# A change to a kernel

A Trainium2 kernel in raw Bass. Each change is traced through the code before it is run; then its result is given, and at the end why.

## The inputs

From the reference program:

~~~python
D_MODEL = 1024
BATCH = 1
SEQ = 256
DEPTH = 1
N_META = 16
EPS = 1e-6
N_BRANCH = 4
POOL_WINDOWS = (2, 4, 8, 16)
POOL_GROUP = 64
POOL_W = POOL_GROUP * 4
MLA_HEADS = 8
QK_NOPE = 64
QK_ROPE = 32
V_DIM = 64
Q_RANK = 256
KV_RANK = 128
ROPE_THETA = 10000.0
MLA_W = MLA_HEADS * V_DIM
Q_BLOCK = 128
CONF_W = 256
CONF_K = 31
SC_W = 256
SC_K = 3
IN_SPLITS = (POOL_W, POOL_W,
             Q_RANK, KV_RANK, QK_ROPE, MLA_W,
             2 * CONF_W, CONF_W,
             3 * SC_W, SC_W,
             N_BRANCH * D_MODEL)
IN_W = sum(IN_SPLITS)
DEPTH_2 = 2
N_MIXERS = 4
HEAD_DIM = 128
CHUNK = 64
GLA_HEADS = 4
GLA_DK = D_MODEL // 2 // GLA_HEADS
GLA_DV = D_MODEL // GLA_HEADS
GLA_GATE_RANK = 16
GLA_GATE_NORMALIZER = 16.0
GLA_COLS = (GLA_HEADS * GLA_DK, GLA_HEADS * GLA_DK, GLA_HEADS * GLA_DV, GLA_HEADS * GLA_DV, GLA_GATE_RANK)
MOBA_HEADS = D_MODEL // HEAD_DIM
MOBA_BLOCK = 256
MOBA_TOPK = 3
MOBA_QCHUNK = 16
MOBA_COLS = (D_MODEL, D_MODEL, D_MODEL)
def setup_inputs(seed=0):
    out = dict(first_inputs(seed))
    for name, value in second_inputs(seed + 1).items():
        if name != "x":
            out[name + "_2"] = value
    return out
def setup_inputs(seed=0):
    import zlib
    import numpy as np
    out = dict(_drawn_inputs(seed))
    spreads = {}
    factors = {'gate_bias': 8.0,
     'q_norm_g': 8.0,
     'kv_norm_g': 7.212,
     'conf_dw_b': 4.417,
     'conf_ln_g': 9.215,
     'conf_ln_b': 20.518,
     'gla_b_gk_2': 8.0,
     'gla_norm_g_2': 26.012,
     'pool_scale': 6.572}
    for name, (base, spread) in spreads.items():
        noise = np.random.default_rng([zlib.crc32(name.encode()), seed]).standard_normal(out[name].shape)
        drawn = base * np.exp(spread * noise) if base else spread * noise
        out[name] = __import__('jax').numpy.asarray(drawn.astype(out[name].dtype))
    for name, factor in factors.items():
        out[name] = (out[name] * factor).astype(out[name].dtype)
    return out
~~~

## The kernel

This version passes the check below. Parts that the changes do not touch are left out, as marked.

~~~python
from contextlib import ExitStack
import numpy as np
import concourse.bass as bass
import concourse.mybir as mybir
F32 = mybir.dt.float32
F32R = mybir.dt.float32r
I32 = mybir.dt.int32
ALU = mybir.AluOpType
ACT = mybir.ActivationFunctionType
AX = mybir.AxisListType
P = 128
ROWS, META, DM = 256, 16, 1024
KEYS = ROWS + META
TILES, KC = ROWS // P, DM // P
# ... lines 15 to 18 left out
SLOT, RING, LEAD, TAIL = 1024, 9, 6, (5, 8)
HEADS, NOPE, ROPE, VD = 8, 64, 32, 64
QK = NOPE + ROPE
CONF_K, SC_K = 31, 3
GLA_H, DK, DV, CH = 4, 128, 256, 64
NCH = ROWS // CH
FFN = 2816
FCH = FFN // P
LAST_H = FFN // 256 - 1
# ... lines 28 to 40 left out
FIRST, COUNT, TOTAL = {}, {}, 0
for _name, _n in STAGES:
    FIRST[_name], COUNT[_name] = TOTAL, _n
    TOTAL += _n
OUTS = ["z%d" % _i for _i in range(13)]
# ... lines 46 to 60 left out
OUT = {_n: _i for _i, _n in enumerate(OUTS)}
# ... lines 62 to 79 left out
TURNED = [(0, 0, 4), (0, 4, 4), (1, 0, 2), (1, 2, 2), (1, 4, 4)]
# ... lines 81 to 122 left out
class Slot:
    def __init__(self, at, index):
        self.at, self.index = at, index
    def ring(self):
        return self.at % RING
def slots(first, count):
    for j in range(count):
# ... lines 130 to 136 stand in the diff
        def place(name, cols, dt=F32):
            cols = [cols] if isinstance(cols, int) else list(cols)
            t = nc.alloc_sbuf_tensor_at(name, [P] + cols, dt, offset=cursor[0])
            cursor[0] += (int(np.prod(cols)) * 4 + 63) // 64 * 64
            return t
        ring_at = cursor[0]
        staged = place("staged", [RING, SLOT])
        cursor[0] = ring_at
        w_lo = place("w_lo", [RING, SLOT], F32R)
        w_hi = place("w_hi", [RING, SLOT], F32R)
        const = place("const", CONST_N)
        vec_rows = place("vec_rows", P)
# ... lines 149 to 160 stand in the diff
        norm_end = cursor[0]
        cursor[0] = norm_at
        pool_a = place("pool_a", [2, KEYS])
        pool_b = place("pool_b", [2, KEYS])
        pooled = place("pooled", [2, ROWS])
# ... lines 166 to 173 stand in the diff
        stats = place("stats", [2, 4, 6])
        half_pi = place("half_pi", 1)
        neg_max = place("neg_max", [2, 2])
# ... lines 177 to 188 left out
        cursor[0] = conv_at
        u_mla = place("u_mla", [4, ROWS])
        assert cursor[0] == conv_end
# ... lines 192 to 195 left out
        cursor[0] = gates_at
# ... lines 197 to 200 left out
        cursor[0] = gates_end
# ... lines 202 to 211 left out
        cursor[0] = early
# ... lines 213 to 218 left out
        cursor[0] = pool_at
# ... lines 220 to 223 left out
        cursor[0] = max(cursor[0], early_end)
# ... lines 225 to 228 left out
        cursor[0] = sc_at
# ... lines 230 to 241 left out
        cursor[0] = mid
        scores = place("scores", [2, S0 + S1])
        probs = place("probs", [2, S0 + S1])
        probsT = place("probsT", [2, 3 * P])
        metaT = place("metaT", [2, ROWS])
        cursor[0] = max(cursor[0], mid_end)
        end1 = cursor[0]
        mixed_at = region + 192
        cursor[0] = mixed_at
# ... lines 251 to 253 left out
        cursor[0] = mixed_at
        gq = place("gq", [GLA_H, ROWS])
        gk = place("gk", [GLA_H, ROWS])
        la = place("la", [GLA_H, ROWS])
        la_e = place("la_e", [GLA_H, ROWS])
        gla_dead = cursor[0]
        gk_low = place("gk_low", ROWS)
        e_cum = place("e_cum", [GLA_H, ROWS])
        state_at = cursor[0]
        reset = place("reset", [GLA_H, ROWS])
        e_inv = place("e_inv", [GLA_H, ROWS])
        e_end = place("e_end", [GLA_H, ROWS])
        state_end = cursor[0]
        cursor[0] = state_at
        state = place("state", [GLA_H, NCH - 1, DV])
        assert cursor[0] == state_end
        qd = place("qd", [GLA_H, ROWS])
        ki = place("ki", [GLA_H, ROWS])
        ke = place("ke", [GLA_H, ROWS])
        ke_rows = place("ke_rows", [GLA_H * TILES, P])
# ... lines 274 to 279 stand in the diff
        o_lo = place("o_lo", [KC, ROWS], F32R)
        assert cursor[0] <= gla_dead
        cursor[0] = mixed_at
        h_hi = place("h_hi", [FCH, ROWS], F32R)
# ... lines 284 to 290 left out
        cursor[0] = mixed_at
        mo_hi = place("mo_hi", [KC, ROWS], F32R)
        mo_lo = place("mo_lo", [KC, ROWS], F32R)
# ... lines 294 to 306 left out
        m_rows, meta_h = flat_gates[0:META, 0:DM], flat_gates[0:META, DM:2 * DM]
# ... lines 308 to 312 left out
        acc = ctx.enter_context(nc.psum_tensor("acc", [P, 2, 2, 512], F32))
        misc = ctx.enter_context(nc.psum_tensor("misc", [P, 4, 512], F32))
        def sem(name):
            return ctx.enter_context(nc.semaphore(name))
        landed = [sem("landed%d" % i) for i in range(RING)]
        rounded, split, weights_used = sem("rounded"), sem("split"), sem("weights_used")
        evacuated = [sem("evacuated%d" % i) for i in range(2)]
        bank_full = [sem("bank_full%d" % i) for i in range(4)]
        bank_read = [sem("bank_read%d" % i) for i in range(4)]
        dve_chain, act_chain, pool_chain = sem("dve_chain"), sem("act_chain"), sem("pool_chain")
# ... lines 323 to 329 stand in the diff
            "mq_roped", "norm_loaded", "normed0", "normed1", "o_gated", "o_rounded", "o_ssq", "pool_loaded",
            "pool_rounded", "pool_split", "pooled_ready", "pos_loaded", "probs_ready", "q_roped", "q_spread",
            "qd_ready", "rstd0", "sc_ready", "sc_rounded", "sc_split", "sc_u", "ssq0",
# ... lines 333 to 338 left out
        def cst(name, n, rows=slice(0, P)):
            return const[rows, CONST[name]:CONST[name] + n]
        ident, ones = cst("ident", P), cst("ones", P)
        def pair(name):
            return OUT[name] % 2
        def await_out(eng, name):
            eng.wait_ge(evacuated[OUT[name] % 2], OUT[name] // 2 + 1)
        def bank(name):
            return misc[:, BANK[name] % 4, :]
# ... lines 348 to 355 left out
        def slot_done(eng, stage, index):
            eng.wait_ge(weights_used, FIRST[stage] + index + 1)
        block = ctx.enter_context(nc.Block())
        @block.sync
        def _(sp):
            def slot_free(sl):
                if sl.at >= RING:
                    sp.wait_ge(weights_used, sl.at + 1 - RING)
            def load(sl, src, cols=None):
# ... lines 365 to 370 left out
                sp.dma_start(dst, src).then_inc(landed[sl.ring()], 16)
# ... lines 372 to 381 left out
            sp.dma_start(x[:, 0, :], d["x"][0, 0:P, :]).then_inc(s["x_loaded"], 16)
            sp.dma_start(m_rows, d["meta_tokens"]).then_inc(s["meta_loaded"], 16)
            sp.dma_start(x[:, 1, :], d["x"][0, P:ROWS, :]).then_inc(s["x1_loaded"], 16)
            sp.dma_start(const[:, 0:2 * P], d["constants"][:, 0:2 * P]).then_inc(s["const_loaded"], 16)
            def vec_row(name, n, loaded):
# ... lines 387 to 389 left out
                sp.dma_start(vec_rows[VEC[name]:VEC[name] + n, :], flat).then_inc(loaded, 16)
# ... lines 391 to 399 left out
            sp.dma_start(const[:, 2 * P:], d["constants"][:, 2 * P:]).then_inc(s["tables_loaded"], 16)
            ukv = d["w_ukv"][0].rearrange("p (h e) -> p h e", h=HEADS)
            for i in range(2):
                sp.dma_start(w_ukv[:, i * HEADS * NOPE:(i + 1) * HEADS * NOPE].rearrange("p (h e) -> p h e", h=HEADS),
                             ukv[:, :, i * NOPE:(i + 1) * NOPE]).then_inc(s["mla_loaded"], 16)
            sp.dma_start(pos_i, d["positions_2"][0].partition_broadcast(32)).then_inc(s["pos_loaded"], 16)
            z_slots(4, 8)
            sp.wait_ge(s["cleared"], 3)
            for g in range(4):
                r = slice(g % 2 * 64, g % 2 * 64 + 64)
                sp.dma_start(w_pool[r, g // 2, r], d["pool_w"][0, g]).then_inc(s["pool_loaded"], 16)
            z_slots(8, 10)
            for c in range(2):
                uq = d["w_uq"][0][c * P:c * P + P, :].rearrange("p (h e) -> p h e", h=HEADS)
                for i, (c0, e0, e1) in enumerate(((0, NOPE, QK), (HEADS * ROPE, 0, NOPE))):
                    sp.dma_start(w_uq[:, c, c0:c0 + HEADS * (e1 - e0)].rearrange("p (h e) -> p h e", h=HEADS),
# ... lines 416 to 423 stand in the diff
            sp.wait_ge(weights_used, 23)
            sp.dma_start(gain[:], d["post_norm_g"][0].partition_broadcast(P)).then_inc(s["gain_loaded"], 16)
            for before, b in (("sc", "pool"), ("pool", "conf"), ("conf", "mla")):
# ... lines 427 to 429 left out
                    gates_half(b, h)
            for sl in slots(FIRST["y_mla"], 4):
                load(sl, k_half(d["w_out_mla"][0], 0, sl.index * 256))
# ... lines 433 to 438 stand in the diff
            by_columns("gla_k", gla, 512)
            by_rows("gla_v1", gla, 1536)
            by_rows("gla_g", gla, 2048)
            by_rows("gla_out", d["gla_w_out_2"][0])
            for layer in range(2):
                gu = d["ffn_w_gu_2"][layer]
                for sl in slots(FIRST["gu%d" % layer], COUNT["gu%d" % layer]):
# ... lines 446 to 453 left out
                for sl in slots(FIRST["down%d" % layer], COUNT["down%d" % layer]):
# ... lines 455 to 462 left out
            sp.wait_ge(s["x_ready0"], 10)
            sp.dma_start(out[0, 0:P, :], x[:, 0, :]).then_inc(s["stored"], 16)
            for hf in range(2):
                sp.wait_ge(s["x_ready1"], 9 + hf)
                cols = slice(hf * 512, hf * 512 + 512)
                rows = P if hf == 0 else P // 2
                sp.dma_start(out[0, P:P + rows, cols], x[0:rows, 1, cols]).then_inc(s["stored"], 16)
            sp.wait_ge(s["stored"], 64)
        @block.tensor
        def _(pe):
# ... lines 473 to 476 left out
            def ready(sl):
                pe.wait_ge(split, sl.at + 1)
# ... lines 479 to 482 left out
            def t_slot(sl, p, half, mv_hi, mv_lo, kcs=4, last=True, halves=2, first=True):
# ... lines 484 to 486 left out
                lo = w_lo[:, sl.ring(), :].rearrange("p (c n) -> p c n", c=4)
# ... lines 488 to 494 left out
            def t_stage(first, count, out0, mv_hi, mv_lo, halves=2):
                for sl in slots(first, count):
                    o = out0 + sl.index // 2
                    if sl.index % 2 == 0 and o >= 2:
                        pe.wait_ge(evacuated[o % 2], o // 2)
                    t_slot(sl, o % 2, sl.index % 2, mv_hi, mv_lo, halves=halves,
                           first=sl.index % 2 == 0, last=sl.index % 2 == 1)
            def wide_slot(sl, p, half):
                ready(sl)
                hi = w_hi[:, sl.ring(), :].rearrange("p (c n) -> p c n", c=4)
                lo = w_lo[:, sl.ring(), :].rearrange("p (c n) -> p c n", c=4)
                for b in range(2):
                    for c in range(4):
                        k = half * 4 + c
                        cols = slice(b * P, b * P + P)
                        def with_both():
# ... lines 511 to 517 stand in the diff
                        else:
                            with_high()
                            mm = with_both()
                mm.then_inc(weights_used, 1)
# ... lines 522 to 527 left out
            def first_slots(turn):
                for half in range(2):
                    sl = Slot(half, half)
                    ring = sl.ring()
                    hi = w_hi[:, ring, :].rearrange("p (c n) -> p c n", c=4)
                    lo = w_lo[:, ring, :].rearrange("p (c n) -> p c n", c=4)
# ... lines 534 to 554 left out
            def n_first(stage, name, tag):
# ... lines 556 to 558 left out
                for t in range(TILES):
                    rows = slice(t * P, t * P + P)
                    for part in range(2):
                        for j in range(2):
# ... lines 563 to 567 left out
                            for q in (2 * j, 2 * j + 1):
# ... lines 569 to 578 left out
                                for c in range(2):
                                    k, cols = q * 2 + c, slice(c * 512, c * 512 + 512)
                                    dst = acc[:, pair(name), t, :]
                                    if part == 0:
# ... lines 583 to 589 stand in the diff
            def n_slots(stage, names, st_hi, st_lo, lo=0, hi=None):
                for i in range(lo, COUNT[stage] if hi is None else hi):
                    sl = Slot(FIRST[stage] + i, i)
# ... lines 593 to 596 left out
                    for c in range(2):
                        cols = slice(c * 512, c * 512 + 512)
                        for t in range(TILES):
                            rows = slice(t * P, t * P + P)
                            k = q * 2 + c
                            mm = exact(acc[:, pair(name), t, :], st_hi[:, k, rows], st_lo[:, k, rows],
                                         w_hi[:, sl.ring(), cols], w_lo[:, sl.ring(), cols],
                                         start=k == 0, stop=k == KC - 1)
                    mm.then_inc(weights_used, 1)
            def n_product(stage, tag, st_hi, st_lo, chunks_ready):
                names = [stage + "0", stage + "1"]
                def quarter(i, t):
                    q, name = i % 4, names[i // 4]
                    sl = Slot(FIRST[stage] + i, i)
                    rows = slice(t * P, t * P + P)
# ... lines 612 to 634 left out
            def open_bank(name):
                u = BANK[name]
                if u >= 4:
                    pe.wait_ge(bank_read[u % 4], u // 4)
                return misc[:, u % 4, :]
# ... lines 640 to 644 left out
            def turn_rows(tag, u):
                t, lo, n = TURNED[u]
                b = open_bank("%s_%d" % (tag, u))
                pe.wait_ge(s["x_ready%d" % t], 2 * (int(tag[1]) - 1) + lo // 4 + 1)
# ... lines 649 to 660 stand in the diff
            keep_awake(open_bank("x0_0"), 3)
            pe.wait_ge(s["rstd0"], 1)
            keep_awake(open_bank("x0_0"), 1)
            def turn_x0(c):
                if c % 4 == 0:
                    pe.wait_ge(s["normed%d" % (c // 4)], 3)
                b = open_bank("x0_%d" % c)
                cols = slice(c * P, c * P + P)
                pe.transpose(b[:, 0:META], meta_h[:, cols], ident[0:META, 0:META])
                for t in range(TILES):
                    tr = pe.transpose(b[:, META + t * P:META + t * P + P], y[:, t, cols], ident)
# ... lines 672 to 674 left out
            def z(lo, hi, meta=True):
                t_stage(lo, hi - lo, lo // 2, x_hi if meta else xm_hi, x_lo if meta else xm_lo)
# ... lines 677 to 722 left out
            def y_slot(b, i, u_hi, u_lo):
# ... lines 724 to 726 left out
                lo = w_lo[:, sl.ring(), :].rearrange("p (c n) -> p c n", c=2)
# ... lines 728 to 774 left out
            def mla_heads(j):
# ... lines 776 to 790 left out
                mm.then_inc(s["heads_done"], 1)
# ... lines 792 to 807 left out
            def y_mla(i, first, last):
# ... lines 809 to 813 left out
                lo = w_lo[:, sl.ring(), :].rearrange("p (c n) -> p c n", c=4)
                for c in range(first, last):
                    if i == 0:
                        pe.wait_ge(s["u_mla_split"], c + 1)
                    for b in range(2):
                        cols = slice(b * P, b * P + P)
                        mm = exact(acc[:, pair("y_mla%d" % i), b, 0:ROWS], hi[:, c, cols], lo[:, c, cols],
# ... lines 821 to 829 left out
            y_mla(2, 0, 4)
            y_mla(3, 0, 4)
            n_product("w_o", "x1", m_hi, m_lo, lambda q: pe.wait_ge(s["m_split"], q + 1))
            n_first("gla_v0", "gla_v0", "x1")
# ... lines 834 to 839 stand in the diff
                for i in range(2):
                    c = 2 * j + i
                    mm = pe.matmul(b[:, i * ROWS:(i + 1) * ROWS], w_gk[96:P, c * DK:(c + 1) * DK], gk_low[96:P, :],
                                   start=True, stop=True)
                filled(mm, "la%d" % j)
            t_stage(FIRST["gla_k"], 4, OUT["gla_k0"], xt_hi, xt_lo)
            n_slots("gla_v1", ["gla_v1"], xt_hi, xt_lo)
            pe.wait_ge(s["qd_ready"], 1)
            pe.wait_ge(s["ki_ready"], 1)
            for j in range(2):
                b = open_bank("sg%d" % j)
                for i in range(4):
                    hd, t = 2 * j + i // 2, i % 2
                    for c in range(2):
                        rows = slice(t * P + c * CH, t * P + c * CH + CH)
                        mm = pe.matmul(b[c * CH:c * CH + CH, i * CH:(i + 1) * CH], ki[:, hd, rows], qd[:, hd, rows],
# ... lines 856 to 884 left out
            pe.wait_ge(s["intra_ready"], 2)
# ... lines 886 to 917 left out
            n_slots("gla_g", ["gla_g0", "gla_g1"], xt_hi, xt_lo, 7, 8)
# ... lines 919 to 922 left out
            n_product("gla_out", "x2", o_hi, o_lo, gated_ready)
            def swiglu(layer):
                tag = "gu%d" % layer
                n_first(tag, "gate%d_rows" % layer, "x2" if layer == 0 else "x4")
                wide_stage(FIRST[tag] + 4, 2, OUT["up%d_0" % layer])
                await_out(pe, "gate%d_rows" % layer)
                for g in range(2):
                    b = open_bank("gt%d_%d" % (layer, g))
                    for c in range(2):
                        for t in range(TILES):
                            tr = pe.transpose(b[:, c * ROWS + t * P:c * ROWS + t * P + P],
# ... lines 934 to 940 stand in the diff
                    sl = Slot(FIRST[tag] + k, k)
                    rows = slice(t * P, t * P + P)
                    pieces = [(hf * 512, acc[:, pair(names[hf]), t, :])]
                    if layer == 1 and t == 1 and hf == 1:
                        pieces = [(512, acc[:, pair(names[1]), 1, 0:256]), (768, bank("last")[:, 0:256])]
                        pieces = [pieces[i] for i in parts]
                    for c0, dst in pieces:
                        cols = slice(c0, c0 + dst.shape[-1])
                        mm = exact(dst, h_hi[:, k, rows], h_lo[:, k, rows],
                                   w_hi[:, sl.ring(), cols], w_lo[:, sl.ring(), cols], start=k == 0, stop=k == FCH - 1)
                    return mm
                def down_ready(k):
                    if k % 2 == 0:
                        pe.wait_ge(s["h_split"], layer * FCH // 2 + k // 2 + 1)
# ... lines 955 to 1039 left out
        def _(act):
# ... lines 1041 to 1046 left out
            def round_slots(upto):
                for at in range(begun[0], min(upto, TOTAL)):
                    k = at % RING
                    act.wait_ge(landed[k], (at // RING + 1) * 16)
# ... lines 1051 to 1053 left out
                    nc.scalar.copy(hi, raw).then_inc(rounded, 1)
# ... lines 1055 to 1057 left out
            def copy_out(dst, src, name, func=ACT.Copy, **kw):
                nc.scalar.activation(dst, src, func, **kw).then_inc(evacuated[OUT[name] % 2], 1)
# ... lines 1060 to 1064 left out
            act.wait_ge(s["cleared"], 1)
            nc.scalar.activation(y[:, 0, :], x[:, 0, :], ACT.Square, accum_out=ssq[:, 0:1])
            act.wait_ge(s["meta_loaded"], 16)
            nc.scalar.activation(meta_h, m_rows, ACT.Square, accum_out=ssq[0:META, 1:2]).then_inc(s["ssq0"], 1)
# ... lines 1069 to 1073 left out
            await_read(act, "vec_g")
# ... lines 1075 to 1081 left out
            for sl in slots(0, COUNT["z"]):
# ... lines 1083 to 1097 left out
                elif what in ("sc_c", "sc_x"):
                    lo = META - SC_K + 1
# ... lines 1100 to 1108 left out
                if what == "sc_gate":
                    act.wait_ge(s["trig_args"], 1)
                    act.wait_ge(s["cleared"], 4)
# ... lines 1112 to 1115 left out
                    nc.scalar.copy(q_rope, bank("uq0")).then_inc(read_sem("uq0"), 1)
# ... lines 1117 to 1122 left out
                    for j in range(HEADS // 2):
                        await_full(act, "kn%d" % j)
                        nc.scalar.copy(kT[0:NOPE, 2 * j, :], bank("kn%d" % j)[0:NOPE, 0:KEYS])
                        nc.scalar.copy(kT[0:NOPE, 2 * j + 1, :], bank("kn%d" % j)[NOPE:P, 0:KEYS]).then_inc(read_sem("kn%d" % j), 1)
                    act.wait_ge(s["cleared"], 5)
                    for i, n in enumerate((META, P, P)):
                        await_full(act, "vt%d" % i)
                        nc.scalar.copy(vt[0:n, i, :], bank("vt%d" % i)[0:n, :]).then_inc(read_sem("vt%d" % i), 1)
                if sl.at == 23:
                    act.wait_ge(s["sc_u"], 1)
                    nc.scalar.copy(u_sc_hi[:], sc_acc[:]).then_inc(s["sc_rounded"], 1)
                if sl.at == 25:
                    await_read(act, "pool")
                    nc.scalar.copy(u_pool_hi[:], pool_gate[:]).then_inc(s["pool_rounded"], 1)
# ... lines 1137 to 1153 left out
            for before, b in (("sc", "pool"), ("pool", "conf")):
                for h in range(2):
                    lead(Slot(FIRST["y_%s%d" % (before, h)], 0))
                    stage = "gate_%s%d" % (b, h)
                    for sl in slots(FIRST[stage], 4):
# ... lines 1159 to 1170 left out
                        if stage == "gate_conf1" and sl.index == 1:
                            act.wait_ge(s["conf_u"], 1)
                            nc.scalar.copy(u_conf_hi[:], conv[:]).then_inc(s["conf_rounded"], 1)
            def mla_probsT(i):
                await_full(act, "pt%d" % i)
                nc.scalar.copy(probsT[:, i % 2, :], bank("pt%d" % i)[:, 0:3 * P]).then_inc(read_sem("pt%d" % i), 1)
                await_full(act, "pm%d" % i)
                nc.scalar.copy(metaT[0:META, i % 2, :], bank("pm%d" % i)[0:META, 0:ROWS]).then_inc(read_sem("pm%d" % i), 1)
            def mla_u_hi(i):
                await_out(act, "heads%d" % i)
                nc.scalar.copy(u_mla_hi[:, i, :], u_mla[:, i, :]).then_inc(s["u_mla_rounded"], 1)
# ... lines 1182 to 1211 left out
            for i in range(4):
# ... lines 1213 to 1216 left out
                nc.scalar.copy(halves(m_hi, i), halves(m, i)).then_inc(s["m_rounded"], 1)
            junk = m[:].rearrange("p c r -> p (c r)")
            def squares(t, hf):
                k = 2 * t + hf
                return nc.scalar.activation(junk[:, k * 512:(k + 1) * 512], acc[:, pair("w_o%d" % hf), t, :], ACT.Square,
                                            accum_out=ssq[:, k:k + 1])
            for sl in slots(FIRST["w_o"], 8):
                if sl.index < 6:
                    lead(sl)
            for hf in range(2):
                act.wait_ge(s["tail_part"], PARTS["w_o"] + hf + 1)
                act.wait_ge(s["m_split"], 4)
                squares(0, hf).then_inc(s["wo_ssq"], 1)
            slot_done(act, "w_o", 3)
            squares(1, 0).then_inc(s["wo_ssq"], 1)
            def round_rows(tag, u):
# ... lines 1233 to 1239 stand in the diff
            def after_tail(stage, tag):
                last = FIRST[stage] + COUNT[stage] - 1
                round_rows(tag, 0)
                if stage == "w_o":
                    slot_done(act, "w_o", 7)
# ... lines 1245 to 1251 left out
            def rows_out(dst, name, stage):
                slot_done(act, stage, 3)
                copy_out(dst, acc[:, pair(name), :, :], name)
            after_tail("w_o", "x1")
# ... lines 1256 to 1295 left out
            def round_gated(hf):
                for j in (2 * hf, 2 * hf + 1):
                    await_full(act, "ot%d" % j)
                    nc.scalar.copy(halves(o_hi, j), bank("ot%d" % j).rearrange("p (c r) -> p c r", c=2)).then_inc(s["o_rounded"], 1)
            for sl in slots(FIRST["gla_g"], 8):
                lead(sl)
                if sl.index == 0:
                    act.wait_ge(s["zeroed"], 2)
                    for j in range(2):
# ... lines 1305 to 1307 left out
                        nc.scalar.copy(intra[CH:P, 4 * j:4 * j + 4, CH:P], b[CH:P]).then_inc(read_sem("sg%d" % j), 1)
# ... lines 1309 to 1324 left out
                if sl.index % 4 == 3:
# ... lines 1326 to 1329 left out
                    else:
                        nc.scalar.activation(gg[:, :, 512:768], acc[:, pair("gla_g1"), :, 0:256], ACT.Silu).then_inc(s["gg1_ready"], 1)
# ... lines 1332 to 1336 left out
            def swiglu(layer):
                tag = "gu%d" % layer
                for sl in slots(FIRST[tag], COUNT[tag]):
# ... lines 1340 to 1350 left out
                    if sl.index >= 8 and sl.index % 4 == 1:
                        b = sl.index // 4
                        gate = "gate%d_%d" % (layer, b)
                        if b < LAST_H:
                            await_out(act, gate)
                            nc.scalar.activation(h_gate[:], gate_sum[:], ACT.Silu).then_inc(s["h_gated"], 1)
# ... lines 1357 to 1359 left out
                    if sl.index in (5, 7) or sl.index >= 8 and sl.index % 4 == 3:
                        if b < LAST_H:
                            act.wait_ge(s["hidden_ready"], layer * (FCH // 2 - 1) + b + 1)
                        else:
                            await_out(act, "up%d_%d" % (layer, b))
                        nc.scalar.copy(halves(h_hi, b), hidden[:]).then_inc(s["h_rounded"], 1)
# ... lines 1366 to 1375 left out
            def moba_probsT(i):
                await_full(act, "mt%d" % i)
                nc.scalar.copy(mprobsT[:, i, :], bank("mt%d" % i)[:, 0:P + ROWS]).then_inc(read_sem("mt%d" % i), 1)
# ... lines 1379 to 1419 left out
        def _(dve):
# ... lines 1421 to 1428 left out
            def split_slots(upto):
                for at in range(begun[0], min(upto, TOTAL)):
                    k = at % RING
                    dve.wait_ge(rounded, at + 1)
                    lo, raw, hi = w_lo[:, k, :], staged[:, k, :], w_hi[:, k, :].bitcast(F32)
                    if FIRST["gla_gk"] <= at < FIRST["gla_q"]:
                        lo, raw, hi = gk_columns(lo), gk_columns(raw), gk_columns(hi)
                    nc.vector.tensor_tensor(lo, raw, hi, ALU.subtract).then_inc(split, 1)
# ... lines 1437 to 1439 left out
            def rest(dst, src, hi):
                return nc.vector.tensor_tensor(dst, src, hi.bitcast(F32), ALU.subtract)
# ... lines 1442 to 1484 left out
            def read(ins, name):
                ins.then_inc(read_sem(name), 1)
            dve.wait_ge(s["x1_loaded"], 16)
            dve.wait_ge(s["cleared"], 1)
# ... lines 1489 to 1498 left out
            await_full(dve, "vec_g")
            read(nc.vector.tensor_copy(vec[:, 0:KC], bank("vec_g")[:, 0:KC]), "vec_g")
            await_read(dve, "vec_g")
# ... lines 1502 to 1551 left out
            def conv_taps(lo, hi):
                for j in range(lo, hi):
                    k = CONF_K - 1 - j
                    for c in range(2):
# ... lines 1556 to 1559 left out
                        else:
                            r0 = max(0, j - META)
                            dve.wait_ge(dve_chain, conv_last[c])
                            ins = nc.vector.scalar_tensor_tensor(conv[:, c, r0:], glu[:, c, META + r0 - j:KEYS - j], w,
# ... lines 1564 to 1609 left out
            for sl in slots(0, COUNT["z"]):
# ... lines 1611 to 1623 left out
                if sl.at == 11:
                    dve.wait_ge(s["glu_ready"], 1)
# ... lines 1626 to 1637 left out
                if sl.at == 24:
                    dve.wait_ge(s["sc_rounded"], 1)
                    rest(u_sc_lo[:], sc_acc[:], u_sc_hi[:]).then_inc(s["sc_split"], 1)
# ... lines 1641 to 1685 left out
            for sl in slots(FIRST["gate_sc"], 8):
                lead(sl)
                if sl.index == 0:
                    dve.wait_ge(s["pool_rounded"], 1)
                    rest(u_pool_lo[:], pool_gate[:], u_pool_hi[:]).then_inc(s["pool_split"], 1)
# ... lines 1691 to 1693 left out
            for before, b in (("sc", "pool"), ("pool", "conf")):
                for h in range(2):
# ... lines 1696 to 1700 left out
                    for sl in slots(FIRST[stage], 4):
# ... lines 1702 to 1710 left out
                        if stage == "gate_conf1" and sl.index == 2:
                            dve.wait_ge(s["conf_rounded"], 1)
                            rest(u_conf_lo[:], conv[:], u_conf_hi[:]).then_inc(s["conf_split"], 1)
# ... lines 1714 to 1727 left out
            def mla_gated(i):
                dve.wait_ge(s["heads_done"], i + 1)
                taken(nc.vector.tensor_tensor(u_mla[:, i, :], acc[:, pair("heads%d" % i), 0, 0:ROWS], mla_gate[:, i, :],
                                              ALU.mult), "heads%d" % i)
            def mla_rest(i):
                dve.wait_ge(s["u_mla_rounded"], i + 1)
                rest(u_mla_lo[:, i, :], u_mla[:, i, :], u_mla_hi[:, i, :]).then_inc(s["u_mla_split"], 1)
# ... lines 1735 to 1750 left out
            for i in range(5):
# ... lines 1752 to 1758 left out
                if i >= 1:
                    dve.wait_ge(s["m_rounded"], i)
                    rest(halves(m_lo, i - 1), halves(m, i - 1), halves(m_hi, i - 1)).then_inc(s["m_split"], 1)
                if i < 4:
                    lead(Slot(FIRST["y_mla"] + i, i))
            def post_gain(t, hf):
                name = "w_o%d" % hf
                cols = slice(hf * 512, hf * 512 + 512)
                ins = nc.vector.tensor_tensor(y[:, t, cols], acc[:, pair(name), t, :], gain[:, cols], ALU.mult)
                if t == TILES - 1:
                    taken(ins, name)
                else:
                    count(ins)
            def rest_rows(tag, u):
# ... lines 1773 to 1780 stand in the diff
            for t in range(TILES):
                dve.wait_ge(s["wo_ssq"], 2 * t + 1)
                post_gain(t, 0)
# ... lines 1784 to 1797 left out
            def residual(t, name, hf, counted=False):
                cols = slice(hf * 512, hf * 512 + 512)
                ins = nc.vector.scalar_tensor_tensor(y[:, t, cols], x[:, t, cols], ALPHA, acc[:, pair(name), t, :], ALU.mult, ALU.add)
# ... lines 1801 to 1814 left out
            def norm_tile(k, t):
# ... lines 1816 to 1823 left out
                dve.wait_ge(s["gain_scaled"], k + 2)
# ... lines 1825 to 1910 left out
            def gate_head(hd):
                if hd == 2:
                    dve.wait_ge(s["gg1_ready"], 1)
# ... lines 1914 to 1921 left out
            def states(hd):
# ... lines 1923 to 1925 left out
                nc.vector.tensor_copy(state[:, hd, 0, :], bank(a)[:, 0:DV]).then_inc(s["state_ready"], 1)
# ... lines 1927 to 1974 left out
            def swiglu(layer):
                tag = "gu%d" % layer
                for sl in slots(FIRST[tag], COUNT[tag]):
# ... lines 1978 to 1981 left out
                    if sl.index in (5, 7) or sl.index >= 8 and sl.index % 4 == 3:
# ... lines 1983 to 1988 left out
                        if b < 2:
                            await_read(dve, "gt%d_%d" % (layer, b))
                        elif wide:
                            dve.wait_ge(s["h_gated"], layer * (LAST_H - 2) + b - 1)
                        else:
                            await_out(dve, "gate%d_%d" % (layer, b))
                        if layer or b:
                            dve.wait_ge(s["h_split"], layer * (FCH // 2) + b)
                        if wide:
                            await_out(dve, up)
                            nc.vector.tensor_tensor(hidden[:], h_gate[:], up_sum[:], ALU.mult).then_inc(s["hidden_ready"], 1)
                        else:
                            taken(nc.vector.tensor_tensor(hidden[:], h_gate[:], out_t(up), ALU.mult), up)
                        dve.wait_ge(s["h_rounded"], layer * (FCH // 2) + b + 1)
                        rest(halves(h_lo, b), hidden[:], halves(h_hi, b)).then_inc(s["h_split"], 1)
# ... lines 2004 to 2049 left out
        def _(pool):
            chained = [0]
            def link(ins):
                chained[0] += 1
# ... lines 2054 to 2060 stand in the diff
            await_out(pool, "z2")
            src, reach = pool_v, 1
            for g, dst in enumerate((pool_a, pool_b, pool_a, pool_b)):
                w = 2 * reach
                lo = w - 1
                link(nc.gpsimd.tensor_tensor(dst[:, :, lo:], src[:, :, lo:], src[:, :, lo - reach:KEYS - reach], ALU.add))
                r = slice(g % 2 * 64, g % 2 * 64 + 64)
                link(nc.gpsimd.tensor_scalar(pooled[r, g // 2, :], dst[r, g // 2, META:], 1.0 / w, None, ALU.mult))
                ins = nc.gpsimd.tensor_tensor(pooled[r, g // 2, :], pooled[r, g // 2, :], pool_v[r, g // 2, META:], ALU.subtract)
# ... lines 2070 to 2077 left out
            nc.gpsimd.tensor_tensor(glu[:], glu[:], glu_g[:], ALU.mult).then_inc(s["glu_ready"], 1)
            await_out(pool, "z5")
            await_out(pool, "z6")
            lo = META - SC_K + 1
            nc.gpsimd.tensor_tensor(sc_x[:, :, lo:], sc_c[:, :, lo:], sc_x[:, :, lo:], ALU.mult).then_inc(s["sc_ready"], 1)
# ... lines 2083 to 2102 left out
            def scale_gain(loaded, n, factor=ROOT_F):
                pool.wait_ge(loaded, n)
                nc.gpsimd.tensor_scalar(gain[:], gain[:], factor, None, ALU.mult).then_inc(s["gain_scaled"], 1)
            scale_gain(s["gain_loaded"], 16, ROOT_F * DM ** 0.5)
# ... lines 2107 to 2115 stand in the diff
                pool.wait_ge(s["x_ready1"], 2 * k + 2)
                pool.dma_start(gain[:], d["ln_g_2"][k // 2, k % 2].partition_broadcast(P)).then_inc(s["norm_loaded"], 16)
                pool.dma_start(shift[:], d["ln_b_2"][k // 2, k % 2].partition_broadcast(P)).then_inc(s["norm_loaded"], 16)
# ... lines 2119 to 2126 left out
            for c in range(2):
                if c == 1:
                    pool.wait_ge(s["intra_ready"], 1)
                blk = intra[c * CH:c * CH + CH, :, c * CH:c * CH + CH]
                nc.gpsimd.affine_select(out=blk, in_=blk, pattern=[[0, GLA_H * TILES], [1, CH]], compare_op=ALU.is_ge, fill=0.0,
                                        base=0, channel_multiplier=-1).then_inc(s["intra_ready"], 1)
            pool.wait_ge(s["gk_loaded"], 32)
            pool.wait_ge(s["intra_ready"], 2)
# ... lines 2135 to 2139 left out
            rest_tile0("x2")
# ... lines 2141 to 2152 left out
            rest_tile0("x4")
# ... lines 2154 to 2170 left out
~~~

## The check

Each version is built for the chip and then run in the instruction-level simulator with its race detector on. The run must end, and the outputs must be finite and agree with the reference within bounds. A version can fail by a data race, a semaphore race, a deadlock, NaN or inf, wrong values, a read of memory that it has not written, or a refusal by the build. The simulator fills memory that was never written with NaN and refuses most reads of bytes that still belong to an earlier tile. The race detector takes semaphore waits and drains, with what follows from them, as order. Queue order serves between TensorE's matmuls and transposes, except in the row-tile case below; on another engine it does not order a compute instruction's write after an earlier compute instruction's read, whatever the distance. It also counts as data races, when nothing orders them, two engines on one PSUM bank and 32-partition quadrant, reads included; two matmuls from different row tiles of one tiling mode into one bank and quadrant; and two Pool instructions in which different Q7 cores both read or both write the same 16 partitions, the cores being counted from each operand's start partition. A wait on an engine's compute instruction covers its earlier compute instructions. Most reads of SBUF or PSUM bytes last written under another tensor's name are refused, padding included.

## Change 1, to the kernel above

~~~diff
--- before.py
+++ after.py
@@ -130,7 +130,8 @@
         yield Slot(first + j, j)
 def lead_of(at):
     return min(LEAD, 3 + at // 2)
-PLANE_PAD = 16
+PITCH = 320
+FFN_PAD = 16
 def hybrid_stack(nc, d, out):
     with ExitStack() as ctx:
         cursor = [(nc.sbuf_base + 63) // 64 * 64]
@@ -149,12 +150,18 @@
         vec = place("vec", P)
         x = place("x", [TILES, DM])
         y = place("y", [TILES, DM])
-        planes = place("x_parts", 2 * KC * KEYS + PLANE_PAD, F32R)
-        x_hi = planes[:, 0:KC * KEYS].rearrange("p (k r) -> p k r", k=KC)
-        x_lo = planes[:, KC * KEYS + PLANE_PAD:].rearrange("p (k r) -> p k r", k=KC)
+        cursor[0] = (cursor[0] + 255) // 256 * 256
+        assert ring_at % 256 == 128
+        planes = place("x_parts", 2 * KC * PITCH, F32R)
+        def plane(at, n):
+            return bass.AP(planes, at, [[2 * KC * PITCH, P], [PITCH, KC], [1, n]])
+        x_hi, x_lo = plane(0, KEYS), plane(KC * PITCH, KEYS)
+        xt_hi, xt_lo = plane(META, ROWS), plane(KC * PITCH + META, ROWS)
+        ffn_lo = plane(KC * PITCH + META + FFN_PAD, ROWS)
+        def low(tag):
+            return ffn_lo if tag in ("x2", "x4") else xt_lo
         def x_pair(k):
-            high = x_hi[:, k, 0:ROWS]
-            return bass.AP(high.tensor, high.offset, [high.ap[0], [KC * KEYS + PLANE_PAD, 2], high.ap[-1]])
+            return bass.AP(planes, k * PITCH + META, [[2 * KC * PITCH, P], [KC * PITCH + FFN_PAD, 2], [1, ROWS]])
         norm_at = cursor[0]
         gain = place("gain", DM)
         shift = place("shift", DM)
@@ -166,8 +173,6 @@
         assert cursor[0] <= norm_end
         cursor[0] = norm_end
         trig = place("trig", [2, ROWS])
-        w_gk = place("w_gk", GLA_H * DK)
-        head_gain = place("head_gain", DV)
         ssq = place("ssq", 8)
         rs = place("rs", [3, 8])
         mu_var = place("mu_var", [2, 2])
@@ -274,6 +279,8 @@
         gv = place("gv", [TILES, GLA_H * DV])
         gg = place("gg", [TILES, GLA_H * DV])
         intra = place("intra", [GLA_H * TILES, P])
+        w_gk = place("w_gk", GLA_H * DK)
+        head_gain = place("head_gain", DV)
         end2 = cursor[0]
         cursor[0] = mixed_at
         o_hi = place("o_hi", [KC, ROWS], F32R)
@@ -323,7 +330,7 @@
         s = {n: sem(n) for n in (
             "cleared", "conf_rounded", "conf_sig", "conf_split", "conf_squared", "conf_u", "conf_zn", "const_loaded",
             "conv_done", "cum_ready", "e_ready", "end_ready", "exp_done", "gain_loaded", "gain_scaled", "gg0_ready",
-            "gg1_ready", "gk_loaded", "glu_ready", "h_gated", "h_rounded", "hidden_ready", "h_split", "heads_done", "intra_ready",
+            "gg1_ready", "gk_cleared", "gk_loaded", "glu_ready", "h_gated", "h_rounded", "hidden_ready", "h_split", "heads_done", "intra_ready",
             "k_spread", "ke_ready", "ki_ready", "kr_roped", "kv_normed", "la_abs", "la_log", "m_added", "m_exp",
             "m_heads_done", "m_max", "m_probs", "m_ready", "m_rounded", "m_split", "g_loaded", "max_ready", "meta_cleared",
             "meta_loaded", "mk_roped", "mla_gates", "mla_loaded", "mo_rounded", "mo_split",
@@ -416,8 +423,6 @@
                                  uq[:, :, e0:e1]).then_inc(s["mla_loaded"], 16)
                     z_slots(10 + 2 * (2 * c + i), 12 + 2 * (2 * c + i))
             z_slots(18, COUNT["z"])
-            sp.dma_start(w_gk[P - 16:P, :], d["gla_w_gk_2"][0]).then_inc(s["gk_loaded"], 16)
-            sp.dma_start(head_gain[:], d["gla_norm_g_2"][0].partition_broadcast(P)).then_inc(s["gk_loaded"], 16)
             def gates_half(b, h):
                 by_columns("gate_%s%d" % (b, h), w_in, GATE_COL0 + BRANCH[b] * DM + h * 512)
             by_columns("gate_sc", w_in, GATE_COL0 + BRANCH["sc"] * DM)
@@ -433,6 +438,9 @@
             by_rows("w_o", d["w_o"][0])
             gla = d["gla_w_in_2"][0]
             by_rows("gla_v0", gla, 1024)
+            slot_done(sp, "w_o", 0)
+            sp.dma_start(w_gk[P - 16:P, :], d["gla_w_gk_2"][0]).then_inc(s["gk_loaded"], 16)
+            sp.dma_start(head_gain[:], d["gla_norm_g_2"][0].partition_broadcast(P)).then_inc(s["gk_loaded"], 16)
             for sl in slots(FIRST["gla_gk"], 2):
                 load(sl, k_half(gla, sl.index, 3088 - P, P), cols=P)
             by_columns("gla_q", gla, 0)
@@ -511,7 +519,7 @@
                             return pe.matmul(acc[:, p, b, :].rearrange("p (s n) -> p s n", s=2), hi[:, c, cols],
                                              x_pair(k), start=k == 0, stop=k == KC - 1)
                         def with_high():
-                            return pe.matmul(acc[:, p, b, 0:ROWS], lo[:, c, cols], x_hi[:, k, 0:ROWS], start=False, stop=False)
+                            return pe.matmul(acc[:, p, b, 0:ROWS], lo[:, c, cols], xt_hi[:, k, :], start=False, stop=False)
                         if k == 0:
                             with_both()
                             mm = with_high()
@@ -583,7 +591,7 @@
                                         pe.matmul(dst, xt_hi[:, k, rows], w_hi[:, sl.ring(), cols], start=k == 0, stop=False)
                                         pe.matmul(dst, xt_hi[:, k, rows], w_lo[:, sl.ring(), cols], start=False, stop=False)
                                     else:
-                                        mm = pe.matmul(dst, xt_lo[:, k, rows], w_hi[:, sl.ring(), cols], start=False,
+                                        mm = pe.matmul(dst, low(tag)[:, k, rows], w_hi[:, sl.ring(), cols], start=False,
                                                        stop=k == KC - 1)
                                 if part == 1 and t == 1:
                                     mm.then_inc(weights_used, 1)
@@ -649,12 +657,11 @@
                 for c in range(n):
                     tr = pe.transpose(b[:, c * P:c * P + P], x[:, t, (lo + c) * P:(lo + c) * P + P], ident)
                 filled(tr, "%s_%d" % (tag, u))
-            xt_hi, xt_lo = x_hi[:, :, 0:ROWS], x_lo[:, :, 0:ROWS]
             xm_hi, xm_lo = x_hi[:, :, META:KEYS], x_lo[:, :, META:KEYS]
             xs_hi, xs_lo = x_hi[:, :, META - SC_K + 1:KEYS], x_lo[:, :, META - SC_K + 1:KEYS]
             pe.wait_ge(s["cleared"], 2)
             for _ in range(10):
-                pe.matmul(open_bank("vec_g")[:, 0:2 * P], w_gk[:, 0:P], w_gk[:, 0:2 * P], start=True, stop=True)
+                pe.matmul(open_bank("vec_g")[:, 0:2 * P], probsT[:, 0, 0:P], probsT[:, 0, 0:2 * P], start=True, stop=True)
             pe.wait_ge(s["const_loaded"], 16)
             pe.wait_ge(s["g_loaded"], 16)
             filled(pe.transpose(open_bank("vec_g")[:, 0:KC], vec_rows[0:KC, :], ident[0:KC, 0:KC]), "vec_g")
@@ -834,6 +841,7 @@
             t_stage(FIRST["gla_gk"], 2, OUT["gla_gk"], xt_hi, xt_lo, halves=1)
             t_stage(FIRST["gla_q"], 4, OUT["gla_q0"], xt_hi, xt_lo)
             pe.wait_ge(s["gk_loaded"], 32)
+            pe.wait_ge(s["gk_cleared"], 1)
             await_out(pe, "gla_gk")
             for j in range(2):
                 b = open_bank("la%d" % j)
@@ -934,7 +942,7 @@
                                               gate_rows[:, t, (2 * g + c) * P:(2 * g + c) * P + P], ident)
                     filled(tr, "gt%d_%d" % (layer, g))
                 wide_stage(FIRST[tag] + 6, COUNT[tag] - 10, OUT["up%d_1" % layer])
-                t_stage(FIRST[tag] + COUNT[tag] - 4, 4, OUT["gate%d_%d" % (layer, LAST_H)], xt_hi, xt_lo)
+                t_stage(FIRST[tag] + COUNT[tag] - 4, 4, OUT["gate%d_%d" % (layer, LAST_H)], xt_hi, ffn_lo)
                 tag = "down%d" % layer
                 names = [tag + "_0", tag + "_1"]
                 def down_half(k, t, hf, parts=(0, 1)):
@@ -1233,7 +1241,7 @@
                 t, lo, n = TURNED[u]
                 name = "%s_%d" % (tag, u)
                 await_full(act, name)
-                nc.scalar.copy(x_hi[:, lo:lo + n, t * P:t * P + P], bank(name)[:, 0:n * P]
+                nc.scalar.copy(xt_hi[:, lo:lo + n, t * P:t * P + P], bank(name)[:, 0:n * P]
                                .rearrange("p (c r) -> p c r", c=n)).then_inc(s["x_rounded"], 1)
                 if t == 0:
                     nc.scalar.copy(y[:, 0, lo * P:(lo + n) * P], bank(name)).then_inc(read_sem(name), 1)
@@ -1773,8 +1781,8 @@
                 t, lo, n = TURNED[u]
                 name = "%s_%d" % (tag, u)
                 dve.wait_ge(s["x_rounded"], 5 * (int(tag[1]) - 1) + u + 1)
-                read(rest(x_lo[:, lo:lo + n, t * P:t * P + P], bank(name)[:, 0:n * P].rearrange("p (c r) -> p c r", c=n),
-                          x_hi[:, lo:lo + n, t * P:t * P + P]), name)
+                read(rest(low(tag)[:, lo:lo + n, t * P:t * P + P], bank(name)[:, 0:n * P].rearrange("p (c r) -> p c r", c=n),
+                          xt_hi[:, lo:lo + n, t * P:t * P + P]), name)
             dve.wait_ge(s["gain_scaled"], 1)
             for sl in slots(FIRST["w_o"], 6):
                 lead(sl)
@@ -2054,7 +2062,7 @@
                 ins.then_inc(pool_chain, 1)
                 pool.wait_ge(pool_chain, chained[0])
             nc.gpsimd.memset(ssq[:], 0.0).then_inc(s["cleared"], 1)
-            nc.gpsimd.memset(w_gk[:], 0.0).then_inc(s["cleared"], 1)
+            nc.gpsimd.memset(probsT[:, 0, 0:2 * P], 0.0).then_inc(s["cleared"], 1)
             nc.gpsimd.memset(w_pool[:], 0.0).then_inc(s["cleared"], 1)
             nc.gpsimd.memset(half_pi[:], float(np.pi / 2)).then_inc(s["cleared"], 1)
             nc.gpsimd.memset(vt[:, 0, :], 0.0).then_inc(s["cleared"], 1)
@@ -2107,9 +2115,11 @@
             def rest_tile0(tag):
                 for j in range(2):
                     await_read(pool, "%s_%d" % (tag, j))
-                    nc.gpsimd.tensor_tensor(x_lo[:, 4 * j:4 * j + 4, 0:P], y[:, 0, j * 512:j * 512 + 512]
-                                            .rearrange("p (c r) -> p c r", c=4), x_hi[:, 4 * j:4 * j + 4, 0:P].bitcast(F32),
+                    nc.gpsimd.tensor_tensor(low(tag)[:, 4 * j:4 * j + 4, 0:P], y[:, 0, j * 512:j * 512 + 512]
+                                            .rearrange("p (c r) -> p c r", c=4), xt_hi[:, 4 * j:4 * j + 4, 0:P].bitcast(F32),
                                             ALU.subtract).then_inc(s["x_rest"], 1)
+            slot_done(pool, "w_o", 0)
+            nc.gpsimd.memset(w_gk[96:P - 16, :], 0.0).then_inc(s["gk_cleared"], 1)
             rest_tile0("x1")
             def load_norm(k):
                 pool.wait_ge(s["x_ready0"], 2 * k + 2)
~~~

### Trace

1. Hunks in order.
- `PLANE_PAD` becomes `PITCH = 320`, `FFN_PAD = 16`.
- `planes` is 256-byte aligned, 2·8·320 elements. `assert ring_at % 256 == 128` is added. New views: `xt_hi`, `xt_lo` at column 16, `ffn_lo` at column 32 of the low plane. `x_pair` is rebuilt.
- `w_gk` and `head_gain` leave the permanent area and are placed after `intra`, in the region reused from `mixed_at`.
- New semaphore `gk_cleared`.
- The two `gk_loaded` DMAs move behind `slot_done(sp, "w_o", 0)`.
- `with_high` reads `xt_hi`; `n_first` reads `low(tag)`.
- The old `xt_hi`/`xt_lo` definitions go; warm-up matmuls read `probsT`.
- PE waits for `gk_cleared` ≥ 1 before the `la` matmuls.
- The last `gu` stage reads `ffn_lo`.
- `round_rows` writes `xt_hi`; `rest_rows` and `rest_tile0` write `low(tag)`.
- The second Pool memset clears `probsT[:, 0, 0:256]` instead of `w_gk`.
- Pool waits for `w_o` slot 0, then clears `w_gk[96:112]`.

2. Do the planes stay inside the tensor? The row is 5120 elements. The last `ffn_lo` element is 2560 + 32 + 7·320 + 255 = 5087. For `x_pair(7)`, the start is 2256, the second block starts at 2256 + 2576 = 4832 and ends at 5087. For k = 0 the second block starts at 2592 = 2560 + 16 + 16, which is `ffn_lo[:, 0, 0]`. For k = 4 it is 1296 + 2576 = 3872 = 2592 + 1280. Step 2576 is below the row length and the last element, 5087, is inside the row, so no later dim leaves the partition. Bounds hold.

3. Do writers and readers agree on the low plane? Tags x2 and x4 write `ffn_lo` in `rest_rows` (tile 1) and `rest_tile0` (tile 0). Their readers in `swiglu` are `n_first` through `low(tag)`, `wide_slot` through `x_pair`, and the last `t_stage` with `ffn_lo`. Tags x1 and x3 write `xt_lo`; the printed GLA readers use `xt_lo`. The MoBA stage lines are left out. The only printed callers of `wide_stage` are in `swiglu`. Layer-one readers `xm_*`, `xs_*` are slices of `x_hi`/`x_lo` and follow the new pitch. The printed indices match.

4. Does the 16-column shift of `ffn_lo` open a write-after-read? Old code: every tag wrote columns 0..255, tile t at t·128. New: the x2 tile-0 write covers low-plane columns 32..159, which overlaps x1 tile-1 columns 144..159. All x1 readers are matmuls of GLA stages up to `n_slots("gla_g", ..., 7, 8)`, issued before `gla_out`, and the x2 transposes that gate the writes come after those. Matmuls complete in program order, as the Trainium skill, page "TensorE: Matmul & The Clock Gate", states. For x3, tile-1 writes at 144..271 overlap x2 tile-0 columns, read last in `gu0`, before `down0` and the x3 transposes. Covered by the bank waits.

5. Space and the assertion. Planes grow from 4368 to 5120 elements, +3008 bytes, plus up to 192 of alignment. `w_gk` (2048) and `head_gain` (1024) leave, −3072 bytes. `end2` gains 3072 from its own tail. The total cannot be formed, because lines 284 to 290 and 294 to 306 are left out. The value of `nc.sbuf_base` is not printed, so the assertion cannot be evaluated.

6. Is `probsT[:, 0, 0:256]` safe as warm-up operand? The memset is the second Pool increment of `cleared`, and PE has `pe.wait_ge(s["cleared"], 2)`. The write is under the name `probsT`, fp32 in SBUF like `w_gk` before. The counts 1 to 5 on `cleared` are unchanged. But `probsT` lies in the reused area from `mid`, so other tensors own those bytes early in layer one. Two questions follow.
- Has a DMA already filled them? The early SP loads printed without a wait go to `x`, `m_rows` (in `flat_gates`), `const`, `vec_rows`, `w_ukv`, `pos_i` and `w_uq`. `probsT` starts 2·2·(S0+S1)·4 bytes past `mid`. The lines that place those tensors relative to `mid` are left out, so an overlap is not shown.
- Do later writers follow the warm-up reads? Compute writers that wait on later matmuls are covered by PE order. `w_uq` loads follow `sp.wait_ge(s["cleared"], 3)`, which covers the memset, and `z_slots(8, 10)`, where slot 9 waits `weights_used` ≥ 1, which covers the warm-up matmuls.
The real `probsT` write in `mla_probsT` waits on a later PE transpose. No printed conflict.

7. Where does `w_gk` land? Offsets from `mixed_at`: `gq`, `gk`, `la`, `la_e` 4096 each, to 16384; `gk_low` to 17408; `e_cum` to 21504; state trio to 33792; `qd`, `ki`, `ke` to 46080; `ke_rows` to 50176; `gv`, `gg` 8192 each, to 66560; `intra` to 70656. So `w_gk` holds 70656..72704 and `head_gain` 72704..73728. Earlier owners are layer-one tensors; their placement is left out.

8. Does `weights_used` ≥ `FIRST["w_o"]` + 1 cover earlier users of those bytes? The first `w_o` quarter waits `m_split` ≥ 1, after all four `y_mla` slots in PE order. So all earlier PE reads are done, including `u_mla_hi`, `probsT`. Still live at that point: `m`, `m_hi`, `m_lo`, `junk`, and the last of DVE's gate and `y_mla` consumers in lines 1751 to 1763. `m`, `m_hi`, `m_lo` are three 8 KiB tensors; if they are the three lines after `cursor[0] = mixed_at`, they end at 24576, far below 70656. Whether a live gate buffer reaches offset 70656 is decided by lines left out. The increments of `weights_used` in `n_product` are also unprinted.

9. Can the new waits deadlock? SP waits after issuing the `gla_v0` loads. The `w_o` loads are issued already. The first `gla_gk` slot is at `FIRST["w_o"]` + 12, and `slot_free` waits `weights_used` ≥ `FIRST["w_o"]` + 4, stronger than the new wait. Pool waits after `scale_gain`, whose `gain_scaled` is therefore already raised, and before `rest_tile0("x1")`, which needs x1 transposes that follow `w_o`. No cycle.

10. Who writes what the `la` matmul reads? It reads `w_gk[96:P]`. Pool clears 96..111, the DMA fills 112..127; the partitions are disjoint. PE waits `gk_loaded` ≥ 32, the full sum of both DMAs, and `gk_cleared` ≥ 1. The memset starts at partition 96, a quadrant start, 16 partitions of SBUF. `head_gain` is fully written by its DMA, and Pool has `pool.wait_ge(s["gk_loaded"], 32)`. Later overlays `o_*` stop at `gla_dead`; `h_hi` ends at 22528.

11. Neighbours of the new Pool memset. With cores counted from the operand's start, core 0 writes partitions 96..111 of `w_gk`. The preceding `scale_gain` writes `gain` and the following subtraction writes `xt_lo`, where core 6 serves those partitions. The bytes differ, but the detector's rule names partitions. Before it, `slot_done(pool, "w_o", 0)` may not follow `gain_scaled`; DVE waits `gain_scaled` ≥ 1 before leading `w_o` slots, and slots need `split`, which suggests order. After it, `await_read(pool, "x1_0")` does not follow from `gk_cleared`, which only PE awaits, later, after `n_first("gla_v0")`. So the memset and the `rest_tile0` write are unordered, with core 0 and core 6 both writing partitions 96..111. The Trainium skill, page "GPSIMD Engine Reference", warns that consecutive Pool instructions are no barrier between cores. By the check's stated rule this pair counts as a race.

12. Weighing. Indices, semaphore counts and waits close. Steps 6 and 8 rest on unprinted layout. Step 11 stands on printed lines and holds on every schedule: no wait on `gk_cleared` precedes the Pool subtraction. Some doubt remains on whether the rule needs shared bytes. The forecast is a data race.

Verdict before the run: it fails with a data race (chance of passing: 40 in 100).

### Result

The version failed with a data race.

~~~text
RaceCondition: Serialization hazard (Pool instruction with Q7 core 6 writing SBUF partitions 96-111 then Pool instruction with Q7 core 0 writing SBUF partitions 96-111): the earlier instruction is Pool instruction #39 and engine Pool is only synchronized with Pool instructions through #38 when the current instruction issues; two Q7 cores both reading, or both writing, the same 16 SBUF partitions at the same time can corrupt data and hang the Pool engine (seen on trn2 hardware). Make the Pool engine wait for the earlier instruction's completion before it issues the current one.
Earlier instruction:
I-9623 :  PL TensorScalarPtr wait:S[gain_loaded]>=16 out=[dt.float32@gain_58_set:[[1024, 128], [1, 1024]]] in=[dt.float32@gain_58_set:[[1024, 128], [1, 1024]], -2.074422728721812] op0=AluOpType.mult reverse0=False op1=AluOpType.bypass reverse1=False apply_transpose=False is_tensor_scalar_addr=False is_scalar_tensor_tensor=False is_tensor_tensor_scan=False negate_second_output=False  update:S[gain_scaled]++1
Current instruction:
I-9625 :  PL Memset wait:S[weights_used]>=69 out=[dt.float32@w_gk_133_set+49152:[[512, 16], [1, 512]]] mode=Const constant=0  update:S[gk_cleared]++1
~~~

## Trying a fix

The message pairs two Pool instructions. The earlier, #39, is the multiplication of `gain[:]` in `scale_gain`; it starts at partition 0, so core 6 writes partitions 96-111. The current one is the new memset of `w_gk[96:P - 16, :]`; it starts at partition 96, so core 0 writes them. Its only wait is `weights_used` >= 69, which synchronises Pool through #38 only. Step 11 took this pair to be probably ordered and blamed the next one: `rest_tile0("x1")` also starts at partition 0, and nothing makes Pool wait for the memset first. The added memset line sets off both. A repair can supply Pool's wait for `gain_scaled` before the memset and for `gk_cleared` after it. Clearing all partitions instead would collide with the DMA into 112-127.

~~~diff
--- before.py
+++ after.py
@@ -2120,5 +2120,7 @@
                                             ALU.subtract).then_inc(s["x_rest"], 1)
             slot_done(pool, "w_o", 0)
+            pool.wait_ge(s["gain_scaled"], 1)
             nc.gpsimd.memset(w_gk[96:P - 16, :], 0.0).then_inc(s["gk_cleared"], 1)
+            pool.wait_ge(s["gk_cleared"], 1)
             rest_tile0("x1")
             def load_norm(k):
~~~

The first wait completes the multiplication before the memset, and the second completes the memset before the subtraction, so both core pairs are ordered. Both counts are raised by earlier Pool instructions, so neither wait can deadlock, and no count changes. The risk is a second fault that the first hid: the reused bytes under `w_gk`, `head_gain` and `probsT` have earlier owners in left-out lines, and the moved low plane was checked on printed lines only. Passing is likelier than not. Chance of passing: 80 in 100.

The patched version passed the check.

The run confirms that the two waits together clear the reported race, and that the moved layout holds in the check; the patched version was not run on a chip. The patch cures the fault. Neither wait was tested alone, so the second rests on the code and the check's rule. Pool gives up overlap between the memset and its two neighbours; nothing of the change is undone, and no other printed line needs mending.

## Why change 1 failed

The rule comes from the check: two Pool instructions may not have different Q7 cores write the same 16 partitions unordered, cores being counted from each operand's start partition. Shared bytes are not needed. Before the change the memset covered `w_gk[:]` from partition 0, so the cores agreed with those of its neighbours.

The order that step 11 suggested does not exist. DVE does wait for `gain_scaled` before `for sl in slots(FIRST["w_o"], 6): lead(sl)`, but `lead` likely splits ahead (`LEAD` is 6), so `w_o` slot 0 was likely split before that wait; its body is left out.

The message reports corruption and hangs seen on trn2. The Trainium skill, page "GPSIMD Engine Reference", confirms that consecutive Pool instructions are no barrier.

The trace in hindsight. The outcome was reached through the neighbouring pair. Step 11 found the memset, the cores, the partitions and the rule, but rested the forecast on the memset against `rest_tile0`. The order it infers for the reported pair ("slots need `split`, which suggests order") is false. Step 9's words "whose `gain_scaled` is therefore already raised" are false as well: `scale_gain` stands earlier in the Pool queue, which does not show that it has completed. The absence of a deadlock does not need it. The later pair is a second fault by the check's rule, not run alone; the patched version closes it with the `gk_cleared` wait. Step 12's doubt is settled: `gain` and `w_gk` are placed on different bytes, so shared bytes are not needed. Step 6 wrongly lists `w_uq` among the SP loads printed without a wait: those loads follow `sp.wait_ge(s["cleared"], 3)` and `z_slots(8, 10)`, as the same step says further on. Steps 3, 5, 6 and 8 rested on left-out lines; the patched version keeps that layout, so the assertion, space and overlaps hold in the check.

To carry over. When a change adds a Pool instruction, compare the start partition of each operand with those of the Pool instructions around it. Where different cores would both read or both write the same 16 partitions, the later instruction needs an order after the completion of the earlier one, whether or not the two are adjacent or share bytes. An order inferred through a weight-slot semaphore must be counted with the look-ahead of the slot pipeline.
